# A change to a kernel

A Trainium2 kernel in raw Bass. Each change is traced through the code before it is run; then its result is given, and at the end why.

## The inputs

From the reference program:

~~~python
D_MODEL = 1024
BATCH = 1
SEQ = 512
DEPTH = 1
POOL_WINDOWS = (2, 4, 8, 16)
POOL_GROUPS = len(POOL_WINDOWS)
POOL_GROUP_DIM = D_MODEL // 16
POOL_WIDTH = POOL_GROUPS * POOL_GROUP_DIM
ATTN_PATTERNS = ((128, 1), (512, 4), (2048, 16))
N_ATTN_GROUPS = len(ATTN_PATTERNS)
HEAD_DIM = 64
HEADS_PER_GROUP = 4
N_ATTN_HEADS = N_ATTN_GROUPS * HEADS_PER_GROUP
ATTN_WIDTH = N_ATTN_HEADS * HEAD_DIM
ATTN_OUT_WIDTH = HEADS_PER_GROUP * HEAD_DIM
ROPE_THETA = 10000.0
BLOCK = 128
N_BRANCHES = 2
IN_WIDTH = POOL_WIDTH + 3 * ATTN_WIDTH + N_BRANCHES * D_MODEL
D_FF = ((8 * D_MODEL // 3 + 255) // 256) * 256
N_MOD = 9
EPS = 1e-6
DEPTH_2 = 2
N_MIXERS = 2
N_CONV_LAYERS = (DEPTH_2 + N_MIXERS - 1) // N_MIXERS
N_ATTN_LAYERS = DEPTH_2 // N_MIXERS
CONV_WIDTH = 3
N_HEADS = 16
KV_LATENT = 128
N_IDX_HEADS = 8
IDX_DIM = 64
TOPK_MAX = 256
Q_BLOCK = 128
ATTN_IN_WIDTH = N_HEADS * KV_LATENT + KV_LATENT + N_IDX_HEADS * IDX_DIM + IDX_DIM + N_IDX_HEADS
N_BUCKETS = 32
def setup_inputs(seed=0):
    out = dict(first_inputs(seed))
    for name, value in second_inputs(seed + 1).items():
        if name != "x":
            out[name + "_2"] = value
    return out
def setup_inputs(seed=0):
    import zlib
    import numpy as np
    out = dict(_drawn_inputs(seed))
    spreads = {}
    factors = {'g_norm_ffn1': 4.297,
     'g_norm_mix': 4.205,
     'pool_scale': 2.729,
     'g_norm_ffn2': 4.483,
     'kv_norm_g_2': 8.0,
     'kidx_ln_g_2': 8.0,
     'kidx_ln_b_2': 8.0,
     'router_bg_2': 6.78,
     'router_be_2': 8.0}
    for name, (base, spread) in spreads.items():
        noise = np.random.default_rng([zlib.crc32(name.encode()), seed]).standard_normal(out[name].shape)
        drawn = base * np.exp(spread * noise) if base else spread * noise
        out[name] = __import__('jax').numpy.asarray(drawn.astype(out[name].dtype))
    for name, factor in factors.items():
        out[name] = (out[name] * factor).astype(out[name].dtype)
    return out
~~~

## The kernel

This version passes the check below. Parts that the changes do not touch are left out, as marked.

~~~python
from contextlib import ExitStack
import numpy as np
import concourse.bass as bass
from concourse import mybir
F32 = mybir.dt.float32
I32 = mybir.dt.int32
U32 = mybir.dt.uint32
F32R = mybir.dt.float32r
ALU = mybir.AluOpType
ACT = mybir.ActivationFunctionType
AXX = mybir.AxisListType.X
P = 128
# ... lines 13 to 111 left out
def build(nc, A, out):
    with ExitStack() as ctx:
# ... lines 114 to 138 left out
        ones = sb("ones", [P, P])
# ... lines 140 to 151 left out
        bank = [ctx.enter_context(nc.psum_tensor(f"bank{i}", [P, 512], F32)) for i in range(8)]
        ident = keep[:, CC["ident"]:CC["ident"] + P]
        causal = keep[:, CC["causal"]:CC["causal"] + P]
        before = keep[:, CC["before"]:CC["before"] + P]
# ... lines 156 to 299 left out
        def ada_chunks(n):
            for _ in range(n):
# ... lines 302 to 395 left out
        def high(i):
            which, n = splits[i]
            _, nk, cols, _, _ = streams[which][n]
# ... lines 399 to 424 left out
        def chunk(which, n):
            _, nk, cols, _, _ = streams[which][n]
# ... lines 427 to 429 left out
        ATT = dict(mm=16, s=16, max=16, e=16, ri=16, p=16, tp=8, pt=8, pv=16, y=8)
# ... lines 431 to 436 left out
        def _(sp):
            def load(which, n):
                src, nk, cols, _, _ = streams[which][n]
                slot = slots[which][n]
                sp.dma_start(wview(slot, nk, cols), src).then_inc(sem(f"w_{slot}"), 16)
            def matrix(layer, j, e, q, s):
# ... lines 443 to 446 left out
                sp.wait_ge(sem(f"moe{layer}_{('ab', 'ab', 'y')[j]}"), q * 2 + (s - 1))
# ... lines 448 to 502 left out
        def _(pool):
            st = Steps(pool, sem("pool_step"))
            st.did(pool.memset(ones[:], 1.0))
# ... lines 506 to 520 left out
            pool.wait_ge(sem("side_out"), 1)
# ... lines 522 to 617 left out
        def _(act):
# ... lines 619 to 740 left out
            def moe(l):
                A_(BEFORE, before, ACT.Copy).then_inc(sem("moe_ge"), 1)
                A_(ONES, ones[:], ACT.Copy).then_inc(sem("moe_ge"), 1)
# ... lines 744 to 782 left out
            act.wait_ge(sem("side_tp"), 1)
# ... lines 784 to 859 left out
                act.wait_ge(sem("side_tp"), g + 2)
# ... lines 861 to 935 left out
        def _(dve):
# ... lines 937 to 1273 left out
            dve.wait_ge(sem("side_out"), 9)
# ... lines 1275 to 1457 left out
                    op0=ALU.mult, op1=ALU.mult).then_inc(sem("ckv"), 1)
            for t in range(TT):
                st.did(STT(out=KI[:, t, 0:64], in0=KI[:, t, 0:64], scalar=DS[:, 212 + t:213 + t], in1=lng[:],
                           op0=ALU.mult, op1=ALU.mult))
            st.wait()
            for t in range(TT):
                st.did(TTn(KI[:, t, 64:128], KI[:, t, 0:64], lnb[:], ALU.add))
            st.wait()
            for t in range(TT):
                nc.vector.tensor_copy(KI[:, t, 0:64], KI[:, t, 64:128]).then_inc(sem("ki"), 1)
            for k in range(KT):
                tile_low(tiles_at["dsa_q"] + k, UQ, k, U[:, k])
            weights_low(split_at["dsa_q"] + 1)
            m = 0
            for qb in range(1, TT):
                n = (qb + 1) * P
                acc = SM[:, qb - 1, 0:n]
                for h in range(IDX_HEADS):
                    dve.wait_ge(sem("idx_relu"), m + 1)
                    w = W8[:, qb, h:h + 1]
                    if h == 0:
                        TSc(acc, IR[:, m % 2, 0:n], w, None, ALU.mult).then_inc(sem("idx_acc"), 1)
                    else:
                        STT(out=acc, in0=IR[:, m % 2, 0:n], scalar=w, in1=acc, op0=ALU.mult, op1=ALU.add)\
                            .then_inc(sem("idx_acc"), 1)
                    m += 1
                    dve.wait_ge(sem("idx_acc"), m)
                st.did(TTn(acc[:, n - P:n], acc[:, n - P:n], causal, ALU.add))
            st.wait()
            for r in range(TOPK // 8):
                if r in (0, 4, 7, 9, 12, 14):
                    weights_low(split_at["dsa_q"] + 2 + (0, 4, 7, 9, 12, 14).index(r))
                for qb in range(1, TT):
                    acc = SM[:, qb - 1, 0:(qb + 1) * P]
                    st.did(nc.vector.max(DS[:, 224 + 8 * qb:232 + 8 * qb], acc))
                st.wait()
                for qb in range(1, TT):
                    acc = SM[:, qb - 1, 0:(qb + 1) * P]
                    st.did(nc.vector.match_replace(acc, DS[:, 224 + 8 * qb:232 + 8 * qb], acc, TAKEN))
                st.wait()
            TSc(CAUSAL[:, 0], causal, -1.0, None, ALU.mult).then_inc(sem("mask"), 1)
            nc.vector.tensor_copy(IDENT[:, 0], ident).then_inc(sem("mask"), 1)
            for qb in range(1, TT):
                n = (qb + 1) * P
                TSc(MASK[:, qb - 1, 0:n], SM[:, qb - 1, 0:n], TAKEN / 2, -NEG, ALU.is_gt, ALU.mult)\
                    .then_inc(sem("mask"), 1)
            units = [(qb, h) for qb in range(TT) for h in range(HEADS2)]
            dve.wait_ge(sem("bias_dma"), 80)
            for i in range(len(units) + 8):
                if i < len(units):
                    qb, h = units[i]
                    n = (qb + 1) * P
                    S = S2[:, i % 4, 0:n]
                    dve.wait_ge(sem("att_mm"), ATT["mm"] + i + 1)
                    if i >= 4:
                        dve.wait_ge(sem("att_tp"), ATT["tp"] + i - 3)
                    nc.vector.tensor_tensor_reduce(S, bank[i % 2][:, 0:n], TOE[:, h, SEQ - n:SEQ], 1.0, 3.0e38,
                                                   ALU.add, ALU.min, DS[:, i:i + 1]).then_inc(sem("att_max"), 1)
                if 0 <= i - 1 < len(units):
                    u = i - 1
                    dve.wait_ge(sem("att_e"), ATT["e"] + u + 1)
                    nc.vector.reciprocal(DS[:, 128 + u:129 + u], DS[:, 64 + u:65 + u]).then_inc(sem("att_ri"), 1)
                if i >= 3 and i % 2 == 0 and i - 3 < len(units):
                    u = i - 3
                    n = (units[u][0] + 1) * P
                    dve.wait_ge(sem("att_tp"), ATT["tp"] + u + 1)
                    if u >= 8:
                        dve.wait_ge(sem("att_pv"), ATT["pv"] + u // 4 - 1)
                    nc.vector.tensor_copy(probs(u), bank[3][:, 0:n].rearrange("p (j q) -> p j q", q=P))\
                        .then_inc(sem("turned_odd"), 1)
                for g in given_at(i - 1):
                    qb, h = units[4 * g]
                    dve.wait_ge(sem("att_pv"), ATT["pv"] + g + 1)
                    nc.vector.tensor_copy(Q2[:, h:h + 4, qb * P:qb * P + P],
                                          bank[4 + g % 2][:].rearrange("p (h q) -> p h q", h=4)).then_inc(sem("att_y"), 1)
            dve.wait_ge(sem("resid"), 8)
            out_low("dsa_out", HEADS2, lambda k: Q2[:, k], UP, lambda: deep_out("dsa_out", 4, 2, 0), half_at=6)
            layer_norm(2, lambda t: deep_out("dsa_out", 4, 2, 1, (t,)))
            moe(1)
        @block.tensor
# ... lines 1538 to 1543 stand in the diff
                    pe.wait_ge(sem("ada_mod"), a - 1)
                for j in range(2):
                    x = mm(bank[at + r % 2][:, P * j:P * j + P], buf[:, (r if half is None else half) % 2, 0, P * j:P * j + P],
                           ones[:], start=True, stop=True)
                x.then_inc(sem("ada_mm"), 1)
            def ada_columns(a):
                landed(pe, "a", a)
                if a >= 2:
                    pe.wait_ge(sem("ada_mod"), a - 1)
                w = chunk("a", a)
                for j in range(2):
                    for k in range(KT):
                        x = mm(bank[4 + a % 2][:, P * j:P * j + 1], w[:, k, P * j:P * j + P], csil[:, k:k + 1],
                               start=(k == 0), stop=(k == KT - 1))
                x.then_inc(sem("ada_mm"), 1)
            def sums(i, k, first_, ready, n):
                pe.wait_ge(sem(ready), n)
                for t in range(TT):
                    x = mm(bank[0][:, t:t + 1], U[:, k, P * t:P * t + P], ones[:, 0:1],
                           start=(first_ and t == 0), stop=(k == KT - 1 and t == TT - 1))
                if k == KT - 1:
                    x.then_inc(sem("sumsq"), 1)
            def rstd(i):
                for t in range(TT):
                    pe.wait_ge(sem("diag"), TT * i + t + 1)
                    x = mm(bank[6][:, P * t:P * t + P], ones[:], diag[:, t], start=True, stop=True)
                x.then_inc(sem("rstd"), 1)
            def norm(i):
                for k in range(5, KT):
                    sums(i, k, k == 0, "squares", 8 * (i - 1) + k + 1)
                rstd(i)
            pe.wait_ge(sem("csil"), 1)
            for a in range(0, ADA_FIRST, 2):
                ada(a, a, half=a // 2)
                ada_columns(a + 1)
                if a == 2:
                    pe.wait_ge(sem("x_in"), 16)
                    pe.wait_ge(sem("keep"), 16)
                    for k in range(KT):
                        if k >= 4:
                            pe.wait_ge(sem("x_h"), k - 3)
                        for t in range(TT):
                            i = tp(bank[k % 4][:, P * t:P * t + P], xtok[:, t, P * k:P * k + P], ident)
                        i.then_inc(sem("x_tp"), 1)
# ... lines 1588 to 1593 stand in the diff
                           start=first_ and n == 0, stop=last_ and n == 2)
                return i
            def ffn(i):
                a, b, g, base, s0 = sem("ffn_a"), sem("ffn_b"), sem("ffn_g"), FT * i, split_at[f"ffn{i}"]
                def pair(c, r, it):
                    for s in range(2):
                        if it is not None or r > 0:
                            pe.wait_ge(g, c * 2 + (base + s - 1))
                        if s == 0 and it is None and r == 0:
                            pe.wait_ge(sem("w_low"), s0 + 2)
                        if it is None and r == s == 0:
                            for k in range(KT):
                                pe.wait_ge(sem("t_low"), tiles_at[f"ffn{i}"] + k + 1)
                                for which, sm in enumerate((a, b)):
                                    x = passes(bank[which][:], both(s0 + which), (k, slice(0, P)),
                                               (UP[0][:, k], UP[1][:, k]), k == 0, k == KT - 1)
                                    if k == KT - 1:
                                        x.then_inc(sm, 1)
                        for which, sm in enumerate((a, b)) if it is not None or r + s else ():
                            if s == 0:
                                pe.wait_ge(sem("w_low"), c * 2 + (s0 + which + 1))
                            w = both(s0 + 2 * r + which)
                            for k in range(KT):
                                x = passes(bank[2 * s + which][:], w, (k, slice(P * s, P * s + P)),
                                           (UP[0][:, k], UP[1][:, k]), k == 0, k == KT - 1)
                            x.then_inc(sm, 1)
                        if i == 0:
                            for a_ in (ada_of(r)[1:] if s else ada_of(r)[:1]):
                                ada(a_ if it is None else it * 6 + a_, a_)
                pair(0, 0, None)
                with pe.Fori(0, 3) as it:
                    for r in range(3):
                        pair(it * 3 + (1 + r), 1 + r, it)
                pair(10, 10, None)
                pe.wait_ge(g, base + FT)
                if i == 0:
                    pe.wait_ge(sem("ada_mod"), ADA_FFN)
                outproj(f"ffn{i}_out", FT, UP, 1 + 2 * i)
            def outproj(name, kts, x, norm_no=None):
                i, t = split_at[name], tiles_at[name]
                n = -(-kts // 4)
                def product(half, c, k, d):
                    q = half * n + c
                    at = 4 * (q % 2) + k - 4 * c
                    return passes(bank[4 * half + d][:], both(i + q), (k - 4 * c, slice(P * d, P * d + P)),
                                  (x[0][:, at], x[1][:, at]), k == 0, k == kts - 1)
                for half in range(2):
                    for c in range(n):
                        tiles = range(4 * c, min(4 * c + 4, kts))
                        pe.wait_ge(sem("w_low"), i + half * n + c + 1)
                        if half == 0 or c < n - 1:
                            for k in tiles:
                                pe.wait_ge(sem("t_low"), t + k + (half * kts if kts > KT else 0) + 1)
                                for d in range(4):
                                    last = product(half, c, k, d)
                            last.then_inc(sem(name + "_used"), 1)
                            continue
                        if norm_no is not None:
                            sums(norm_no, 0, True, "presum", 1 + OUTS.index(name))
                        pe.wait_ge(sem("t_low"), t + kts + (kts if kts > KT else 0))
                        for d in range(4):
                            for k in tiles:
                                last = product(half, c, k, d)
                            if d < 3:
                                last.then_inc(sem("out_bank"), 1)
                            else:
                                last.then_inc(sem(name + "_used"), 1)
                            if d == 2 and norm_no is not None:
                                sums(norm_no, 4, False, "squares", 8 * norm_no - 3)
            def token_output(name, kts, x, turn, logits):
                i, tl, n = split_at[name], tiles_at[name], kts // 4
                def product(half, c, k, t):
                    q = half * n + c
                    at = 4 * (q % 2) + k - 4 * c
                    w = both(i + q)
                    for m, (a, b) in enumerate(((x[0], w[0]), (x[0], w[1]), (x[1], w[0]))):
                        last = mm(bank[4 * half + t][:], a[:, at, P * t:P * t + P], b[:, k - 4 * c, :],
                                  start=(k == m == 0), stop=(k == kts - 1 and m == 2))
                    return last
                def ready(half, c):
# ... lines 1674 to 1707 left out
            def logits_of(l, t):
                pe.wait_ge(sem("u_low"), 8 * l + t + 1)
                pe.wait_ge(sem("u_high"), 8 * l + t + 1)
                for k in range(KT):
                    x = mm(bank[0][:, 72 * t:72 * t + 72], U[:, k, P * t:P * t + P], rw[:, l, k],
# ... lines 1713 to 1716 left out
            def rot(r):
# ... lines 1718 to 1723 left out
                mm(bank[4 + r % 2][:], rotm, src, start=True, stop=True).then_inc(sem("rot"), 1)
            landed(pe, "a", mix_at[7])
            w = chunk("a", mix_at[7])
            for k in range(KT):
                pe.wait_ge(sem("u"), k + 1)
                for t in range(TT):
                    x = mm(bank[t][:, 0:256], U[:, k, P * t:P * t + P], w[:, k, :], start=(k == 0), stop=(k == KT - 1))
# ... lines 1731 to 1734 left out
            for m in range(4, MIX):
# ... lines 1736 to 1743 left out
                                   (UM[0][:, k], UM[1][:, k]), k == 0, k == KT - 1)
                else:
                    t = m - 18
                    pe.wait_ge(sem("w_low"), split_at["mix"] + 9)
                    lo = slots["a"][mix_at[8]]
                    for k in range(KT):
                        w = [v[:, at:at + 2, 256 * k:256 * k + 256] for v, at in ((WHM, 1), (ring_low, lo))]
                        for n, (a, b) in enumerate(((UM[0], w[0]), (UM[0], w[1]), (UM[1], w[0]))):
                            x = mm(bank[m % 4][:].rearrange("p (g n) -> p g n", g=2), a[:, k, t:SEQ:CLASSES], b,
                                   start=(k == n == 0), stop=(k == KT - 1 and n == 2))
                x.then_inc(sem("mix_tile"), 1)
                if 0 <= m - 8 < 12:
                    rot(m - 8)
                if m < 18 and m % 2 and 3 <= c < 3 + ADA_ALL - ADA_FFN:
                    ada(ADA_FFN + c - 3, ADA_FFN + c - 3, 6, AC_MIX)
            pe.wait_ge(sem("pool_d"), 1)
            pe.wait_ge(sem("wpool"), 64)
            for k in range(2):
                mm(bank[6 + k][:], wpool[:, k], PD[:, k], start=True, stop=True).then_inc(sem("yp_mm"), 1)
            def scores(p):
                hp, c = p // CLASSES, p % CLASSES
                pe.wait_ge(sem("att_s"), 2 * p)
                for g in range(3):
                    for s in range(2):
                        R = slice(64 * s, 64 * s + 64)
                        keys = K[R, hp, :] if g == 0 else K[R, 2 * g + hp, c:SEQ:CLASSES]
                        dst = bank[2 * s][:] if g == 0 else bank[2 * s + 1][:, P * (g - 1):P * g]
                        x = mm(dst, Q[R, 2 * g + hp, c:SEQ:CLASSES], keys, start=True, stop=True)
                        if g == 2:
                            x.then_inc(sem("att_mm"), 1)
            def branch_gate(g):
                i = split_at["gates"] + g // 2
                pe.wait_ge(sem("w_low"), i + 1)
                pe.wait_ge(sem("mix_evac"), MIX + g)
                for k in range(KT):
                    x = passes(bank[7][:], both(i), (k, slice(P * (g % 2), P * (g % 2) + P)),
                               (UM[0][:, k], UM[1][:, k]), k == 0, k == KT - 1)
                x.then_inc(sem("mix_tile"), 1)
            def turned(p):
                pe.wait_ge(sem("att_p"), 2 * p + 2)
                pe.wait_ge(sem("att_y"), p)
                for s in range(2):
                    for j in range(6):
                        dst = bank[4 + s][:, P * j:P * j + P] if j < 4 else bank[6][:, P * (2 * s + j - 4):P * (2 * s + j - 3)]
                        x = tp(dst, S1[:, 2 * (p % 2) + s, P * j:P * j + P], ident)
                x.then_inc(sem("att_tp"), 1)
            def values(p):
                hp, c = p // CLASSES, p % CLASSES
                pe.wait_ge(sem("att_pt"), p + 1)
                for j in range(6):
                    v = V[:, 0, j] if j < 4 else V[:, j - 3, c]
                    for s in range(2):
                        h = 2 * hp + s
                        x = mm(bank[4][64 * s:64 * s + 64, 0:P], v[:, 64 * h:64 * h + 64], PT1[:, s, P * j:P * j + P],
                               start=(j == 0), stop=(j == 5))
                        if j == 5:
                            x.then_inc(sem("att_pv"), 1)
            pe.wait_ge(sem("mix_evac"), MIX)
            pe.wait_ge(sem("rope"), 12)
            pe.wait_ge(sem("yp"), 2)
            scores(0)
            branch_gate(0)
            for p in range(1, 8):
                scores(p)
                branch_gate(2 * p - 1)
                turned(p - 1)
                branch_gate(2 * p)
                values(p - 1)
            turned(7)
            branch_gate(15)
            values(7)
            n = first["branch"]
            landed(pe, "a", n)
            landed(pe, "a", n + 1)
            pe.wait_ge(sem("att_y"), 8)
            for d in range(KT):
                if d >= 2:
                    pe.wait_ge(sem("merged"), d - 1)
                for b, y in enumerate((YP, YA)):
                    for k in range(2):
# ... lines 1824 to 1829 stand in the diff
            ffn(1)
            norm(3)
            def residual(g):
                pe.wait_ge(sem("normed"), 32)
                if g >= 2:
                    pe.wait_ge(sem("side_out"), g)
                for k in range(4):
                    x = tp(bank[6 + g % 2][:, P * k:P * k + P], U[:, 4 * (g % 2) + k, P * (g // 2):P * (g // 2) + P], ident)
                x.then_inc(sem("side_tp"), 1)
            for j in range(4):
                for s in range(2):
                    d = 2 * j + s
                    if d >= 2:
                        pe.wait_ge(sem("conv_bc"), d - 1)
                    names = ("conv_c", "conv_h", "conv_b")
                    if d == 0:
                        pe.wait_ge(sem("w_low"), split_at["conv"] + 2)
                        for k in range(KT):
                            pe.wait_ge(sem("t_low"), tiles_at["conv"] + k + 1)
                            for which in range(2):
                                x = passes(bank[which][:], both(split_at["conv"] + which), (k, slice(0, P)),
                                           (UP[0][:, k], UP[1][:, k]), k == 0, k == KT - 1)
                                if k == KT - 1:
                                    x.then_inc(sem(names[which]), 1)
                    for which in range(3) if d else (2,):
                        n = split_at["conv"] + 3 * j + which
                        pe.wait_ge(sem("w_low"), n + 1)
                        w = both(n)
                        for k in range(KT):
                            x = passes(bank[3 * s + which][:], w, (k, slice(P * s, P * s + P)),
# ... lines 1860 to 1871 stand in the diff
                        mm(bank[5][:, 64 * t:64 * t + 64], BEFORE if j == t else ONES, EA[:, j],
                           start=(j == 0), stop=(j == t))
# ... lines 1874 to 1879 stand in the diff
                               start=(t == j == 0), stop=(t == TT - 1 and j == 1))
                    if t == TT - 1:
                        x.then_inc(sem("moe_gather"), 1)
                for t in range(TT):
                    pe.wait_ge(sem("moe_sel"), 8 * l + t + 1)
                    pe.wait_ge(sem("xt_low"), 4 * l + t + 1)
                    for k in range(KT):
                        gather(0, k, t)
                pe.wait_ge(sem("moe_sel"), 8 * l + 8)
                for k in range(KT):
                    pe.wait_ge(sem("moe_xst"), 16 * l + k + 1)
                    for t in range(TT):
                        gather(1, k, t)
                pe.wait_ge(sem("moe_wsplit"), 2 * l + 2)
                pe.wait_ge(sem("moe_xst"), 16 * l + 12)
                for c in range(2):
                    for t in range(TT):
                        for j, picked in enumerate((FIRST, SEL)):
                            x = mm(bank[2 + c][0:2, :], WH[:, TT * j + t], picked[:, t, 512 * c:512 * c + 512],
                                   start=(t == j == 0), stop=(t == TT - 1 and j == 1))
                x.then_inc(sem("moe_wrow"), 1)
                pe.wait_ge(sem("moe_xst"), 16 * l + 16)
                pe.wait_ge(sem("moe_plan"), l + 1)
                n = pe.value_load(plan[0:1, 1:2], min_val=EXPERTS // 2, max_val=MAX_ROUNDS * EXPERTS // 2)
                def up(e, landed16, s):
                    pe.wait_ge(sem(f"moe{l}_xw"), e + 1)
                    for which in range(2):
                        pe.wait_ge(sem(f"w_m{l}{3 * s + which}"), landed16)
                    for k in range(KT):
                        for f in range(2):
                            c0 = D_EXP * k + f
                            x = mm(bank[s][64 * f:64 * f + 64, 0:2 * P].rearrange("p (w n) -> p w n", w=2),
                                   XW[:, s, k], ring[:, 3 * s:3 * s + 2, c0:c0 + 2 * P - 1:2],
                                   start=(k == 0), stop=(k == KT - 1))
                    x.then_inc(sem(f"moe{l}_ab"), 1)
                def turn(e, s):
                    pe.wait_ge(sem(f"moe{l}_h"), e + 1)
                    tp(bank[2 + s][:, 0:P], HB[:, s], ident).then_inc(sem(f"moe{l}_tp"), 1)
                def down(e, landed16, s):
                    pe.wait_ge(sem(f"moe{l}_ht"), e + 1)
                    pe.wait_ge(sem(f"moe{l}_add"), e)
                    pe.wait_ge(sem(f"w_m{l}{3 * s + 2}"), landed16)
                    w = wview(3 * s + 2, 2, D)
                    for d in range(KT):
                        for f in range(2):
                            for r in (0, 64):
                                x = mm(bank[4 + s][r:r + 64, WIN * d:WIN * d + WIN],
                                       w[:, f, P * d + r:P * d + r + 64], HM[:, s, WIN * f:WIN * f + WIN],
                                       start=(f == 0), stop=(f == 1))
                    x.then_inc(sem(f"moe{l}_y"), 1)
                up(0, 16, 0)
                up(1, 16, 1)
                pe.wait_ge(sem("moe_wrow_out"), 2 * l + 2)
                for s in range(2):
                    turn(s, s)
                    down(s, 16, s)
                up(2, 32, 0)
                for s in range(8):
                    x = tp(bank[6][:, 2 * s:2 * s + 2], WROW[0:2, s // 4, P * (s % 4):P * (s % 4) + P], ident[0:2, 0:2])
                x.then_inc(sem("moe_wcol"), 1)
                for g in range(8):
                    if g >= 3:
                        pe.wait_ge(sem("moe_swt"), 8 * l + g - 2)
                    for t in range(TT):
                        x = tp(bank[(1, 3, 7)[g % 3]][:, P * t:P * t + P], SEL32[:, t, P * g:P * g + P], ident)
                    x.then_inc(sem("moe_swtp"), 1)
                pe.wait_ge(sem("moe_swt"), 8 * l + 8)
                with pe.Fori(2, n) as i:
                    turn(i * 2 - 2, 0)
                    up(i * 2 - 1, i * 16, 1)
                    down(i * 2 - 2, i * 16, 0)
                    turn(i * 2 - 1, 1)
                    up(i * 2, i * 16 + 16, 0)
                    down(i * 2 - 1, i * 16, 1)
                but_last, last = ends(pe)
                turn(but_last, 0)
                up(last, n * 16, 1)
                down(but_last, n * 16, 0)
                turn(last, 1)
                down(last, n * 16, 1)
# ... lines 1960 to 1967 left out
                def tokens_back(half, t):
                    if half:
                        pe.wait_ge(sem("ht"), 8 * (1 + 2 * l) + t + 1)
                    for s in range(8):
                        for j, part in enumerate((YSH, YSL)):
                            x = mm(bank[4 + t][:], SWT[s][:, P * t:P * t + P], part[half][:, s],
# ... lines 1974 to 1994 left out
            mm(bank[6][0:HEADS2, :], RB[0:BUCKETS], BKT[0:BUCKETS, 0:512], start=True, stop=True)
            mm(bank[7][0:HEADS2, 0:P], RB[0:BUCKETS], BKT[0:BUCKETS, 512:640], start=True, stop=True)\
                .then_inc(sem("vb_mm"), 1)
            def qi(b, w, c0):
                for k in range(KT):
                    x = mm(bank[b][:], w[:, k, c0:c0 + P], U[:, k], start=(k == 0), stop=(k == KT - 1))
# ... lines 2001 to 2003 left out
            for t in range(TT):
                for k in range(KT):
                    x = mm(bank[4][:, P * t:P * t + P], U[:, k, P * t:P * t + P], w[:, k, 0:P],
# ... lines 2007 to 2015 left out
            for t in range(TT):
                for k in range(KT):
                    x = mm(bank[5][:, 72 * t:72 * t + 72], U[:, k, P * t:P * t + P], w[:, k, P:200],
# ... lines 2019 to 2022 left out
            pe.wait_ge(sem("w_low"), i + 1)
            w = both(i)
            for j in range(2):
                for k in range(KT):
                    pe.wait_ge(sem("t_high"), tiles_at["dsa_q"] + k + 1)
                    for n in range(2):
                        mm(query_bank(j)[:], w[n][:, k, P * j:P * j + P], UQ[0][:, k], start=(k == n == 0), stop=False)
            for j in range(2):
                for k in range(KT):
                    pe.wait_ge(sem("t_low"), tiles_at["dsa_q"] + k + 1)
                    x = mm(query_bank(j)[:], w[0][:, k, P * j:P * j + P], UQ[1][:, k], start=False, stop=(k == KT - 1))
                x.then_inc(sem("dsa_q"), 1)
            pe.wait_ge(sem("ckv"), 4)
            pe.wait_ge(sem("vb"), 2)
            for t in range(TT):
                x = tp(bank[6][:, P * t:P * t + P], CKV[:, t], ident)
            x.then_inc(sem("kv_tp"), 1)
            pe.wait_ge(sem("ki"), 4)
            for t in range(TT):
                x = tp(bank[7][:, P * t:P * t + P], KI[:, t], ident)
            x.then_inc(sem("kv_tp"), 1)
            pe.wait_ge(sem("kvt"), 2)
            pe.wait_ge(sem("qi"), 4)
            m = 0
            for qb in range(1, TT):
                for h in range(IDX_HEADS):
                    if m == 2:
                        pe.wait_ge(sem("q2"), 2)
                    if m >= 4:
                        pe.wait_ge(sem("idx_relu"), m - 3)
                    R = slice(64 * (h % 2), 64 * (h % 2) + 64)
                    n = (qb + 1) * P
                    mm(bank[m % 4][:, 0:n], QI[R, h // 2, P * qb:P * qb + P], KIT[R, 0:n], start=True, stop=True)\
                        .then_inc(sem("idx_mm"), 1)
                    m += 1
            for h in range(2, HEADS2):
                i = split_at["dsa_q"] + h // 2
                pe.wait_ge(sem("w_low"), i + 1)
                if h >= 6:
                    pe.wait_ge(sem("q2"), h - 3)
                for k in range(KT):
                    x = passes(query_bank(h)[:], both(i), (k, slice(P * (h % 2), P * (h % 2) + P)),
                               (UQ[0][:, k], UQ[1][:, k]), k == 0, k == KT - 1)
                x.then_inc(sem("dsa_q"), 1)
            units = [(qb, h) for qb in range(TT) for h in range(HEADS2)]
            def logits(u):
                qb, h = units[u]
                n = (qb + 1) * P
                if u >= 2:
                    pe.wait_ge(sem("att_max"), ATT["max"] + u - 1)
                mm(bank[u % 2][:, 0:n], Q2[:, h, qb * P:qb * P + P], CKVT[:, 0:n], start=True, stop=False)
                mm(bank[u % 2][:, 0:n], IDENT[:, 0], MASK[:, qb - 1, 0:n] if qb else CAUSAL[:, 0], start=False, stop=True)\
                    .then_inc(sem("att_mm"), 1)
            pe.wait_ge(sem("q2"), 16)
            pe.wait_ge(sem("idx_relu"), 24)
            pe.wait_ge(sem("mask"), 5)
            def turned(u):
                if u % 2:
                    pe.wait_ge(sem("turned_odd"), u // 2 + 1)
                else:
                    pe.wait_ge(sem("att_pt"), ATT["pt"] + u // 2 + 1)
            for i in range(len(units) + 7):
                if i < len(units):
                    logits(i)
                if 0 <= i - 3 < len(units):
                    u = i - 3
                    pe.wait_ge(sem("att_p"), ATT["p"] + u + 1)
                    if u >= 2:
                        turned(u - 2)
                    for j in range(units[u][0] + 1):
                        x = tp(bank[2 + u % 2][:, P * j:P * j + P], S2[:, u % 4, P * j:P * j + P], ident)
                    x.then_inc(sem("att_tp"), 1)
                g, j = (i - 7) // 4, (i - 7) % 4
                if i >= 7 and g < 16 and j <= units[4 * g][0]:
                    qb = units[4 * g][0]
                    if j == 0:
                        turned(4 * g + 2)
                        turned(4 * g + 3)
                        if g >= 2:
                            pe.wait_ge(sem("att_y"), ATT["y"] + g - 1)
# ... lines 2103 to 2108 stand in the diff
_WEIGHTS = ["x", "positions", "w_ada", "w_ffn1_in", "w_ffn1_out", "w_in", "w_pool", "w_pool_branch",
            "w_attn_branch", "w_out", "w_ffn2_in", "w_ffn2_out"]
_WEIGHTS2 = ["conv_w_in", "conv_w_out", "attn_w_in", "kv_norm_g", "kidx_ln_g", "kidx_ln_b", "attn_w_out",
             "rel_bias", "router_wg", "router_bg", "router_we", "router_be", "exp_w1", "exp_w3", "exp_w2"]
_SQUEEZE = {"w_ada", "w_ffn1_in", "w_ffn1_out", "w_in", "w_pool", "w_pool_branch", "w_attn_branch", "w_out",
            "w_ffn2_in", "w_ffn2_out", "conv_w_in", "conv_w_out", "attn_w_in", "attn_w_out"}
def kernel(**inputs):
    import numpy as _np
    import concourse.bacc as _bacc
    from concourse import mybir as _mybir
    from concourse.bass_utils import run_bass_kernel_spmd as _run
    nc = _bacc.Bacc("TRN2", target_bir_lowering=False, num_devices=1)
    arrays, A = {}, {}
    def give(name, a):
        a = _np.ascontiguousarray(a)
        arrays[f"in_{name}"] = a
        A[name] = nc.dram_tensor(f"in_{name}", a.shape, _mybir.dt.from_np(a.dtype), kind="ExternalInput").ap()
    for name in _WEIGHTS + _WEIGHTS2:
        a = _np.asarray(inputs[name if name in _WEIGHTS else name + "_2"])
        give(name, a[0] if name in _SQUEEZE else a)
    parts = []
    for name in ("b_ada", "g_norm_ffn1", "g_norm_mix", "g_norm_ffn2", "g_final", "c", "pool_scale",
                 "conv_k_2", "ln1_g_2", "ln1_b_2", "ln2_g_2", "ln2_b_2"):
        parts.append(_np.asarray(inputs[name]).reshape(-1, P).T)
    give("params", _np.concatenate(parts, axis=1))
    give("consts", constants())
    out = nc.dram_tensor("out_0_dram", (1, SEQ, D), F32, kind="ExternalOutput").ap()
    build(nc, A, out)
    r = _run(nc, [arrays], core_ids=[0])
    return r.results[0]["out_0_dram"]
~~~

## The check

Each version is built for the chip and then run in the instruction-level simulator with its race detector on. The run must end, and the outputs must be finite and agree with the reference within bounds. A version can fail by a data race, a semaphore race, a deadlock, NaN or inf, wrong values, a read of memory that it has not written, or a refusal by the build. The simulator fills memory that was never written with NaN and refuses most reads of bytes that still belong to an earlier tile. The race detector takes semaphore waits and drains, with what follows from them, as order. Queue order serves between TensorE's matmuls and transposes, except in the row-tile case below; on another engine it does not order a compute instruction's write after an earlier compute instruction's read, whatever the distance. It also counts as data races, when nothing orders them, two engines on one PSUM bank and 32-partition quadrant, reads included; two matmuls from different row tiles of one tiling mode into one bank and quadrant; and two Pool instructions in which different Q7 cores both read or both write the same 16 partitions, the cores being counted from each operand's start partition. A wait on an engine's compute instruction covers its earlier compute instructions. Most reads of SBUF or PSUM bytes last written under another tensor's name are refused, padding included.

## Change 1, to the kernel above

~~~diff
--- before.py
+++ after.py
@@ -1538,6 +1538,9 @@
         def _(pe):
             mm, tp = nc.tensor.matmul, nc.tensor.transpose
             pe.wait_ge(sem("pool_step"), 1)
+            def unused(n, b):
+                for _ in range(n):
+                    mm(bank[b][:, 0:P], ones[:], ones[:], start=True, stop=True)
             def ada(a, r, at=4, buf=AC, half=None):
                 pe.wait_ge(sem("ada_step"), steps_before(a) + ADA_STEPS)
                 if not isinstance(a, int) or a >= 2:
@@ -1588,6 +1591,7 @@
                 if a == 4:
                     rstd(0)
                     tp(bank[7][0:64, 0:P], par[:, PC["ln1_g"]:PC["ln1_g"] + 64], ident).then_inc(sem("side_tp"), 1)
+            unused(28, 0)
             def passes(o, w, cols, x, first_, last_):
                 for n, (a, b) in enumerate(((w[0], x[0]), (w[0], x[1]), (w[1], x[0]))):
                     i = mm(o, a[:, cols[0], cols[1]], b,
@@ -1824,6 +1828,7 @@
                         x = mm(bank[(2 * d + b) % 4][:], chunk("a", n + b)[:, k, P * d:P * d + P], y[:, k],
                                start=(k == 0), stop=(k == 1))
                 x.then_inc(sem("merge_ab"), 1)
+            unused(28, 5)
             pe.wait_ge(sem("merged"), 8)
             outproj("mix_out", KT, UP_MIX, 2)
             norm(2)
@@ -1860,12 +1865,14 @@
                                        (UP[0][:, k], UP[1][:, k]), k == 0, k == KT - 1)
                         x.then_inc(sem(names[which]), 1)
                     residual(d)
+            unused(12, 7)
             pe.wait_ge(sem("conv_bc"), 8)
             pe.wait_ge(sem("side_out"), 9)
             pe.wait_ge(sem("rows"), 16 * 12)
             token_output("conv_out", KT, UP, lambda t: turn_tokens(0, t), lambda t: logits_of(0, t))
             def moe(l):
                 pe.wait_ge(sem("moe_ge"), 7 * l + 2)
+                unused(40, 7)
                 pe.wait_ge(sem("moe_ea"), l + 1)
                 for t in range(TT):
                     for j in range(t + 1):
@@ -1874,6 +1881,7 @@
                 for j in range(TT):
                     x = mm(bank[5][:, 256:320], ONES, EA[:, j], start=(j == 0), stop=(j == 3))
                 x.then_inc(sem("moe_rank"), 1)
+                unused(16, 7)
                 def gather(c, k, t):
                     for j, part in enumerate((XTH, XTL)):
                         x = mm(bank[k][:], part[:, t, P * k:P * k + P], SEL[:, t, 512 * c:512 * c + 512],
@@ -2103,6 +2111,7 @@
                     x = mm(bank[4 + g % 2][:], CKV[:, j], PT4[:, g % 2, j], start=(j == 0), stop=(j == qb))
                     if j == qb:
                         x.then_inc(sem("att_pv"), 1)
+            unused(30, 6)
             pe.wait_ge(sem("att_y"), ATT["y"] + 16)
             token_output("dsa_out", HEADS2, UP, lambda t: turn_tokens(2, t), lambda t: logits_of(1, t))
             moe(1)
~~~

### Trace

1. The diff, in order:
   - `unused(n, b)`: n single matmuls `ones.T @ ones` into `bank[b][:, 0:P]`, all 128 partitions, with no wait and no increment.
   - After the ada loop: 28 into bank 0.
   - After the branch merge loop: 28 into bank 5.
   - After the conv loop: 12 into bank 7, before `conv_bc`, `side_out` and `rows` are waited for.
   - In `moe(l)`: 40 into bank 7 after the `moe_ge` wait, and 16 into bank 7 after `moe_rank`.
   - After the second attention: 30 into bank 6, before the `att_y` wait.

2. Operands. `ones` is `sb("ones", [P, P])`, filled by `pool.memset(ones[:], 1.0)`. TensorE waits `pool_step` 1 before anything else. The passing code already uses `ones[:]` as stationary in `rstd` and as moving in `ada`. The output is 128 columns of a 512-column F32 bank. Each matmul has start and stop, so no group stays open. Legality is settled, leaving only who else holds each bank.

3. The start flag matters beyond the written columns: the Trainium skill's PSUM page says a first matmul clears the written-bits of the whole 2 KiB bank on the quadrants it touches. An open accumulation group in the same bank would be harmed. For each site, both an open group and a pending reader have to be asked about.

4. Bank 0, 28 matmuls. Earlier users are the x transposes (k = 0 and 4) and the column sums of `sums`. Could a reader still be at work? `rstd(0)` runs at a == 4 and waits `diag` up to 4. The diagonals come out of the sums, and the sums out of the evacuated transposes, so both readers precede that wait in the dependency chain. `ada` defaults to banks 4 and 5, and the side transpose goes to bank 7. The next writer, `pair(0, 0, None)`, begins with its own start. Nothing open, nothing pending.

5. Bank 5, 28 matmuls. Its last writer is `turned(7)` with s = 1, j = 0..3. `values(7)` waits `att_pt` 8 and reads `PT1[:, s, ...]` for both s and all six j, so bank 5 has been copied out. The merge loop uses `bank[(2 * d + b) % 4]`, banks 0 to 3. `outproj` reaches bank 5 only in half 1 and starts anew. This site closes on `att_pt` 8.

6. Bank 7, 12 matmuls. The loop above ends each trip with `residual(d)`, writing `bank[6 + g % 2]`:
   - g = 0: bank 6, no `side_out` wait, `side_tp` goes to 2 (the ln1_g transpose gave 1).
   - g = 3: bank 7, after `side_out` 3.
   - g = 7: bank 7, after `side_out` 7, four transposes into columns 0:512, then `side_tp` goes to 9.

   Since g = 2 waits for 2, and `side_out` starts with one earlier increment (`pool.wait_ge(sem("side_out"), 1)`), the evacuation of residual g brings it to g + 2. The evacuation of g = 7 brings 9.

7. Does anything stand between the transposes of g = 7 and the 12 matmuls? The loop ends with `residual(d)` at d = 7, and the next line is `unused(12, 7)`. `pe.wait_ge(sem("side_out"), 9)` comes two lines later. The last wait passed was `side_out` 7, which covers g = 5, the previous user of bank 7, and not g = 7.

8. The reader: `act.wait_ge(sem("side_tp"), g + 2)` lets ScalarE start on g = 7 at `side_tp` 9, raised by the last transpose. Its read of bank 7 and the 12 writes of columns 0:128 on TensorE are therefore unordered, in the same bank and quadrants. The copy itself is in left-out lines, but the printed counts leave no other purpose for the pair. The PSUM page says two engines on one bank and quadrant at once collide. The first 128 columns of the residual could also be replaced by 128.0.

9. Bank 7 in `moe`. `token_output` writes `bank[4 * half + t]`, so bank 7 for half 1, t = 3. `moe_ge` reaching 7l + 2 shows ScalarE's copies of BEFORE and ONES; whether bank 7's reader is covered rests on left-out lines. The 16 after `moe_rank` follow the `moe_ea` wait, later in the router chain.

10. Bank 6, 30 matmuls. It last held the `CKV` transposes, copied before the `kvt` wait, or a `query_bank`, covered by `q2` 16. The attention uses banks 0 to 5, so this site is quiet.

11. Weighing: steps 6 to 8 give an unordered pair on every schedule, since no semaphore links the evacuation of g = 7 to the 12 matmuls. Wrong values could also follow, but the race detector should speak first. No wait was added that could hang. The forecast is a data race on bank 7 after the conv loop.

Verdict before the run: it fails with a data race (chance of passing: 4 in 100).

### Result

The version failed with a data race.

~~~text
PsumBankConflict: PSUM bank conflict (core 0): Activation READ(bank7) and the earlier PE WRITE(bank7) both use PSUM bank 7, partitions 0-31, and nothing orders them: the earlier instruction is PE instruction #5405 and engine Activation is only synchronized with PE instructions through #5395.
Prior Instruction I-11403 :  PE Matmult out=[dt.float32@bank7_set:[[512, 128], [1, 128]]] in=[dt.float32@ones_set:[[128, 128], [1, 128]], dt.float32@ones_set:[[128, 128], [1, 128]]] start_tensor_calc=True stop_tensor_calc=True tile_size=(128, 128) tile_position=(0, 0) 
Current Instruction I-2028 : ACT Activation wait:S[side_tp]>=9 out=[dt.float32@H_set+3584:[[4096, 128], [1, 512]]] in=[dt.float32@bank7_set:[[512, 128], [1, 512]], 0, 1, 0] func=ActivationFunctionType.Copy  update:S[side_out]++1
~~~

## Trying a fix

Steps 7 and 8 found it. PE #5405 is one of the 12 `unused` writes; Activation I-2028 reads bank 7 after `side_tp` 9, synchronized only through PE #5395. Its own increment brings `side_out` to 9, so the writes belong behind that wait, still ahead of `rows`.

~~~diff
--- before.py
+++ after.py
@@ -1866,7 +1866,7 @@
                         x.then_inc(sem(names[which]), 1)
                     residual(d)
-            unused(12, 7)
             pe.wait_ge(sem("conv_bc"), 8)
             pe.wait_ge(sem("side_out"), 9)
+            unused(12, 7)
             pe.wait_ge(sem("rows"), 16 * 12)
             token_output("conv_out", KT, UP, lambda t: turn_tokens(0, t), lambda t: logits_of(0, t))
~~~

At `side_out` 9 the last residual's read of bank 7 has completed, so the 12 writes follow every printed reader there. No semaphore count changes, and later TensorE writes keep queue order. The remaining risk is a race that this one hid, chiefly the 40 writes to bank 7 in `moe`, whose earlier readers are likely covered by the `u_low` and `u_high` waits in `logits_of`, though left-out lines decide it. Chance of passing: 82 in 100.

The patched version passed the check.

The run confirms that the 12 writes are ordered after the read once they follow `side_out` 9; the patched version was not run on a chip. The patch cures the fault and keeps every added matmul. It gives up their overlap with both waits, and the order behind `conv_bc` 8 is more than bank 7 needs. The forecast's remark on `moe` guessed at left-out lines; the run reported no conflict there.

## Why change 1 failed

Two engines on one PSUM bank and 32-partition quadrant need an order between them, reads included, as the check states. Before the change, the wait for `side_out` 9 stood ahead of the next printed PE writes and guarded the bank.

A chip could be harmed too (not run): the Trainium skill's PSUM page says TensorE writing and ScalarE reading one bank and quadrant at once raises a collision error and mostly gives the reader wrong data.

The trace in hindsight. The forecast of a data race on bank 7 after the conv loop was right, and steps 6 to 8 decided it.

Step 4 is false in "The diagonals come out of the sums", and in counting the column sums of `sums` among the earlier users of bank 0. No printed call to `sums` precedes `rstd(0)`; the printed calls are in `norm` and `outproj`, both later. The printed PE waits also cover only the first four `x_h` counts, so the reader of bank 0's k = 4 transposes is ordered by left-out lines.

Step 9 rested on left-out lines, and step 10 partly, since `query_bank` is not printed. The patched version keeps the added matmuls on banks 0, 5, 6 and both bank 7 sites in `moe`, so the checker found no conflict there.

To carry over. When filler matmuls are added to a PSUM bank, find the accesses by other engines, reads or writes, to that bank in the quadrants that the filler writes. Each must be ordered with the filler: for an earlier one, check that TensorE has already waited for its increment or for one that follows from it. A wait placed after the filler, or a count covering only an earlier use of the bank, does not by itself order them.
